# A change to a kernel

A Trainium2 kernel in Tile. Each change is traced through the code before it is run; then its result is given, and at the end why.

## The inputs

From the reference program:

~~~python
D_MODEL = 1024
BATCH = 1
SEQ = 256
DEPTH = 2
GRID_W = 64
CTX_LEN = 256
HEAD_DIM = 64
A_Q_HEADS = 16
A_KV_HEADS = 4
A_GROUP = A_Q_HEADS // A_KV_HEADS
WINDOW = 128
BLOCK = 128
B_HEADS = D_MODEL // (2 * HEAD_DIM)
N_EXPERTS = 16
N_GROUPS = 4
GROUP_SIZE = N_EXPERTS // N_GROUPS
TOP_K = 2
GROUP_SCORE_K = 2
D_EXPERT = D_MODEL // 2
ROPE_THETA = 10000.0
N_A_LAYERS = (DEPTH + 1) // 2
N_B_LAYERS = DEPTH // 2
DEEPNORM_ALPHA = (2 * DEPTH) ** 0.25
DEEPNORM_BETA = (8 * DEPTH) ** -0.25
LN_EPS = 1e-6
SUBLN_EPS = 1e-5
NEG_INF = -1e30
ATTN_SCALE = HEAD_DIM ** -0.5
kernel_name = "hybrid_swa_diffattn_sharedrouter_moe_dit"
F32 = jnp.float32
_drawn_inputs = setup_inputs
def setup_inputs(seed: int = 0) -> dict:
    key = jax.random.key(seed)
    ks = jax.random.split(key, 22)
    def nrm(k, shape, scale):
        return jax.random.normal(k, shape, F32) * scale
    D = D_MODEL
    qa = A_Q_HEADS * HEAD_DIM
    kva = A_KV_HEADS * HEAD_DIM
    dq = B_HEADS * 2 * HEAD_DIM
    return {
        "x": nrm(ks[0], (BATCH, SEQ, D), 1.0),
        "c": nrm(ks[1], (BATCH, D), 1.0),
        "ctx": nrm(ks[2], (BATCH, CTX_LEN, D), 1.0),
        "c_ctx": nrm(ks[3], (D,), 1.0),
        "w_ada": nrm(ks[4], (DEPTH, D, 6 * D), 0.5 * D ** -0.5),
        "b_ada": nrm(ks[5], (DEPTH, 6 * D), 0.02),
        "wqkv_a": nrm(ks[6], (N_A_LAYERS, D, qa + 2 * kva), D ** -0.5),
        "wo_a": nrm(ks[7], (N_A_LAYERS, qa, D), qa ** -0.5 * DEEPNORM_BETA),
        "sink_a": nrm(ks[8], (N_A_LAYERS, A_Q_HEADS), 0.5),
        "wqkv_b": nrm(ks[9], (N_B_LAYERS, D, 3 * dq), D ** -0.5),
        "wo_b": nrm(ks[10], (N_B_LAYERS, dq, D), dq ** -0.5 * DEEPNORM_BETA),
        "lambda_b": nrm(ks[11], (N_B_LAYERS, 4, HEAD_DIM), 0.1),
        "subln_b": 1.0 + nrm(ks[12], (N_B_LAYERS, 2 * HEAD_DIM), 0.02),
        "ln_attn_g": 1.0 + nrm(ks[13], (DEPTH, D), 0.02),
        "ln_attn_b": nrm(ks[14], (DEPTH, D), 0.02),
        "ln_ffn_g": 1.0 + nrm(ks[15], (DEPTH, D), 0.02),
        "ln_ffn_b": nrm(ks[16], (DEPTH, D), 0.02),
        "w_router": nrm(ks[17], (D, N_EXPERTS), D ** -0.5),
        "router_bias": nrm(ks[18], (N_EXPERTS,), 0.01),
        "w_gate": nrm(ks[19], (DEPTH, N_EXPERTS, D, D_EXPERT), D ** -0.5),
        "w_up": nrm(ks[20], (DEPTH, N_EXPERTS, D, D_EXPERT), D ** -0.5),
        "w_down": nrm(ks[21], (DEPTH, N_EXPERTS, D_EXPERT, D), D_EXPERT ** -0.5 * DEEPNORM_BETA),
    }
def setup_inputs(seed=0):
    import zlib
    import numpy as np
    out = dict(_drawn_inputs(seed))
    spreads = {}
    factors = {'b_ada': 3.048,
     'sink_a': 43.319,
     'lambda_b': 5.329,
     'subln_b': 113.424,
     'router_bias': 2.817}
    for name, (base, spread) in spreads.items():
        noise = np.random.default_rng([zlib.crc32(name.encode()), seed]).standard_normal(out[name].shape)
        drawn = base * np.exp(spread * noise) if base else spread * noise
        out[name] = __import__('jax').numpy.asarray(drawn.astype(out[name].dtype))
    for name, factor in factors.items():
        out[name] = (out[name] * factor).astype(out[name].dtype)
    return out
~~~

## The kernel

This version passes the check below. Parts that the changes do not touch are left out, as marked.

~~~python
import math
from contextlib import ExitStack
import concourse.bass as bass
import concourse.tile as tile
from concourse import mybir
from concourse.bass import ds
from concourse._compat import with_exitstack
FT = mybir.dt.float32
FR = mybir.dt.float32r
BF = mybir.dt.bfloat16
I32 = mybir.dt.int32
AF = mybir.ActivationFunctionType
OP = mybir.AluOpType
AX = mybir.AxisListType
D = 1024
NT = 4
# ... lines 17 to 32 left out
C_LOW = 1212
C_QM2 = 1340
# ... lines 35 to 39 left out
NCON = 1438
NPAR = 561
FIXED = (0, 1, 2), (7, 11, 15)
CAPS = (3, 2, 2, 5, 4, 3, 3, 3, 3, 2, 2, 2, 2, 2, 2, 2), (1, 1, 2, 5, 4, 3, 2, 1, 1, 1, 1, 1, 1, 1, 1, 1)
MOST = 16, 12
@with_exitstack
def backbone(ctx: ExitStack, tc: tile.TileContext, xin, cv, consts, params, w_ada, lnrows, wqkv_a, wo_a,
# ... lines 47 to 53 stand in the diff
    psum = ctx.enter_context(tc.tile_pool(name="psum", bufs=2, space=bass.MemoryType.PSUM))
    small = ctx.enter_context(tc.tile_pool(name="small", bufs=4))
    BANKS = {"b": 6, "tp": 2}
    def bank(tag="b"):
        return psum.tile([128, 512], FT, tag=tag, name=tag, bufs=BANKS[tag])
    def after(i, first, reason, wait=True):
        kind = mybir.DependencyClass.Sync if wait else mybir.DependencyClass.NoSync
        tc.add_manual_dep(i.ins, first.ins.name, mybir.DependencyInfo(kind, mybir.DependencyReason.DATA), reason=reason)
    def warm(n):
        if n:
            ps = bank()
            for _ in range(n):
                nc.tensor.matmul(ps[:, :128], ident, ident, start=True, stop=True)
    def show(name, ap):
        if dbg is not None and name in dbg:
            nc.gpsimd.dma_start(dbg[name], ap)
# ... lines 70 to 84 stand in the diff
    state = {"next": 0, "routed": False, "stop": 999, "behind": None}
    used, loads = {}, []
    pools = [[ring, RING, len(stream), None]]
    lent, lists = {}, {}
    def pump(most=99):
        while state["next"] < min(len(stream), state["stop"]) and most > 0:
            for p in pools:
                if p[1] and state["next"] < p[2]:
# ... lines 93 to 97 left out
            key = stream[state["next"]]
# ... lines 99 to 139 left out
    def widen(name, n, last, start=True):
# ... lines 141 to 148 left out
    con = keep.tile([128, NCON], FT, name="con")
    hpools, opools = [tc.tile_pool(name="hpool0", bufs=1)], [tc.tile_pool(name="opool0", bufs=1)]
    H0, O0 = hpools[0].__enter__(), opools[0].__enter__()
    cvr = O0.tile([16, 128], FT, name="cvr", bufs=1)
    X = keep.tile([128, NT, D], FT, name="X")
# ... lines 154 to 166 left out
    colt = par[:, 0:129]
# ... lines 168 to 172 left out
    ident = con[:, C_ID:C_ID + 128]
    ones = con[:, C_ONE:C_ONE + 128]
    tri = con[:, C_TRI:C_TRI + 128]
    mhalf = keep.tile([128, 1], FT, name="mhalf")
    nc.vector.memset(mhalf, -0.5)
    x2D = [tc.dram_tile([512 * 2 // (l + 1), 512], FT, name=f"x2_{l}") for l in range(2)]
# ... lines 179 to 184 stand in the diff
    nc.scalar.activation(sl, cvr, AF.Silu)
    pc = bank("tp")
    nc.tensor.transpose(pc[:, :16], sl, ident[:16, :16])
    for s in range(2):
        nc.vector.tensor_copy(cst[:, :, s], pc[:, 8 * s:8 * s + 8])
    lam = keep.tile([128, 8], FT, name="lam")
    lscr = O0.tile([128, 64], FT, name="lscr", bufs=1)
    nlam = lam[:, 5:6]
    subg = keep.tile([128, 1], FT, name="subg")
    nc.vector.tensor_scalar(subg, colt[:, 128:129], 1.0 - LAM_INIT, None, op0=OP.mult)
    def lambdas(behind):
        after(nc.vector.tensor_scalar(nsink, nsink, -1.0, None, op0=OP.mult), behind, "less urgent", False)
        for i in range(2):
            m = nc.vector.tensor_tensor(lscr, lamt[:, 128 * i:128 * i + 64], lamt[:, 128 * i + 64:128 * i + 128], op=OP.mult)
            after(m, behind, "less urgent", False)
            nc.vector.tensor_reduce(lam[:, i:i + 1], lscr, op=OP.add, axis=AX.X)
# ... lines 201 to 224 stand in the diff
        g = colt[:, 96 + 8 * l:104 + 8 * l]
        b = colt[:, 112 + 8 * l:120 + 8 * l]
        bt = small.tile([128, 2, 8], FT, name="bt", bufs=1)
# ... lines 228 to 238 stand in the diff
        eng.dma_start(t, src[None, :].to_broadcast([128, D]))
        return t
    def mod_bcast(H, l, z):
        return [row_bcast(H, l, v, z, f"h{i}") for i, v in enumerate((2, 4, 3))]
    def first_rows(H, l):
        return mod_bcast(H, l, 0) + [ln_bcast(H, l, 0, "h3")]
# ... lines 245 to 267 left out
    def project3(pool, ps, hi, lo, w, ts, k0=0, k1=8, between=None):
        steps, split, i = [], None, None
        for k in range(k0, k1):
# ... lines 271 to 283 left out
            steps = []
    def rope(pool, ps, dst, t, nh, both=None):
# ... lines 286 to 311 left out
    def attention_a(A, H, qT):
        kk = [A.tile([128, 4, 512], FR, name=f"kk{i}", bufs=1) for i in range(2)]
        va = A.tile([128, NT, 256], FT, name="va", bufs=1)
        idr = A.tile([128, 128], FR, name="idr", bufs=1)
        nc.scalar.activation(idr, ident, AF.Copy)
        todo = list(rest)
        def next_ada(n=1):
            for _ in range(n):
                if todo:
# ... lines 321 to 326 stand in the diff
            lo = [H.tile([128, 2, 512], FR, name=f"h{p}", bufs=1) for p in range(4)]
            sc = P.tile([128, 2, 8], FT, name="sc1", bufs=1)
            ts = list(range(NT))
            ps = [bank() for _ in ts]
            def scales(i):
                ada(A, 0, 2 + i)
                nc.vector.tensor_scalar(sc[:, :, 4 * i:4 * i + 4], modc[:, 0, :, 8 + 4 * i:12 + 4 * i], 1.0, None, op0=OP.add)
            def ready(k, split, _):
# ... lines 335 to 338 left out
            for i in range(2):
                ada(A, 0, i)
                project3(P, ps, hi, lo, weight("kva", i).rearrange("p (k n) -> p k n", k=4), ts, 4 * i, 4 * i + 4,
                         between=ready)
# ... lines 343 to 368 left out
            def between(s, k):
                if s == 0 and 0 < k < 5:
                    keys(k - 1)
                if k in (2, 4, 6):
                    next_ada()
            for s in range(2):
                ps = [bank() for _ in ts]
                project3(P, ps, hi, lo, weight("qkva", s).rearrange("p (k n) -> p k n", k=8), ts,
                         between=lambda k, *_: between(s, k))
# ... lines 378 to 384 left out
        with tc.tile_pool(name="core", bufs=1) as P:
            return heads_a(P, H, qT, kk, va, idr, next_ada, todo)
    def heads_a(P, H, qT, kk, va, idr, next_ada, todo):
# ... lines 388 to 405 left out
        class Unit:
# ... lines 407 to 436 left out
            def turn(self, kc):
                if kc >= self.nk // 128:
                    return
                pt = bank("tp")
                for g in range(4):
                    nc.tensor.transpose(pt[:, 128 * g:128 * g + 128], self.pr[g][:, 128 * kc:128 * kc + 128], ident)
                pT = P.tile([128, 512], FT, name="pT", bufs=8)
                if kc % 2:
                    nc.vector.tensor_copy(pT, pt)
                else:
                    nc.scalar.activation(pT, pt, AF.Copy)
                self.pT.append(pT)
# ... lines 449 to 472 left out
        for n, key in enumerate(order + [None]):
# ... lines 474 to 499 left out
    def attention_b(P, H, O, L, hi, lo, oT, ps):
        cm = tc.tile_pool(name="half0", bufs=1, side="right", reuse_waits="tile")
        top = tc.tile_pool(name="half1", bufs=1, reuse_waits="tile")
        G = P.tile([128, 2, D], FT, name="rows2", bufs=1)
        for i in range(2):
            nc.sync.dma_start(G[:, i], lnrows[0, 2 + i:3 + i, :].to_broadcast([128, D]))
        F = [cm.__enter__(), top.__enter__()]
# ... lines 507 to 515 left out
        later = []
        def between(s, k, i):
            if later and k >= (2 if s > 1 else 4):
                later.pop(0)(i)
            if s == 4 and k:
                update(k - 1, i)
            if s == 3 and k == 1:
                update(7, i)
            if s == 3 and k > 2 or s in (1, 5):
                heads.step(i)
            if s == 5 and k in (3, 5, 7):
                heads.step(i)
        def turn(i, s, t, q):
            pt = bank("tp")
            for j in range(4):
                tp = nc.tensor.transpose(pt[:, 128 * j:128 * j + 128], q[:, 128 * j:128 * j + 128], ident)
                after(tp, i, "less urgent", False)
            c = slice(128 * t, 128 * t + 128)
            for m in range(2):
                own, other = slice(64 * m, 64 * m + 64), slice(64 - 64 * m, 128 - 64 * m)
                src = pt[own].rearrange("p (j k) -> p j k", j=4)
                if s > 1:
                    x = kk[s % 2]
                    halves(src, x[own, :, m, c], x[other, :, m, c])
                    continue
                x = qh[s % 2]
                for r in (own, other):
                    nc.scalar.activation(x[r, :, m, c], src, AF.Copy, scale=SCALE)
                nc.vector.scalar_tensor_tensor(ql[s % 2][own, :, c], src, SCALE, x[own, :, m, c].bitcast(FT),
                                               op0=OP.mult, op1=OP.subtract)
        for s in SLICES:
            ts = list(range(NT if s > 1 else 2))
            if s != 2:
                ps = [bank() for _ in ts]
                project3(P, ps, hi, lo, weight("qkvb", s).rearrange("p (k n) -> p k n", k=8), ts,
                         between=lambda k, _, i, s=s: between(s, k, i))
# ... lines 552 to 567 left out
    def Heads(P, H, O, L, kk, qh, ql, vb, oT):
        state = {}
        class Unit:
# ... lines 571 to 581 left out
            def score(self, m, behind=None):
                ps = bank()
                f, j = self.f, self.h % 4
                own = slice(64 * m, 64 * m + 64)
# ... lines 586 to 602 left out
            def turn(self, behind=None):
                pt = bank("tp")
                for kc in range(4):
                    x = nc.tensor.transpose(pt[:, 128 * kc:128 * kc + 128], self.pr[:, 0, 128 * kc:128 * kc + 128], ident)
                    if behind:
                        after(x, behind, "less urgent", False)
                self.aT = P.tile([128, 512], FT, name="aT" if self.n < 8 else ("aT", "wh", "wl")[self.n % 3], bufs=2)
                nc.scalar.activation(self.aT, pt, AF.Copy)
# ... lines 611 to 621 left out
        def normed_heads(u, po):
# ... lines 623 to 634 left out
            def rest(behind=None):
                pt = bank("tp")
                for j in range(4):
                    x = nc.tensor.transpose(pt[:, 128 * j:128 * j + 128], od[:, j, :], ident)
                    if behind:
                        after(x, behind, "less urgent", False)
                nc.scalar.activation(oT[:, 4 * s:4 * s + 4, 128 * t:128 * t + 128],
                                     pt.rearrange("p (j k) -> p j k", j=4), AF.Copy, scale=subg)
            return rest
        keys = [(t, 4 * f + h) for f in range(2) for t in range(2) for h in range(4)]
        us, later = [], []
# ... lines 646 to 648 left out
        def steps():
# ... lines 650 to 665 left out
        walk = steps()
# ... lines 667 to 670 left out
        def rest():
            while "over" not in state:
                walk.send(None)
        def run(top):
            rows = first_rows(H, 1)
            for n in range(10, 16 + 3):
# ... lines 677 to 688 left out
                if n > 10:
                    r = us[n - 3].value()
                    if r:
                        later.append((n + 4, r))
            return rows, [r for _, r in later]
        Heads.step, Heads.rest, Heads.run = step, rest, run
        return Heads
    gates = [keep.tile([128, 2, NT], FT, name="gates")] * 2
    ixx = [keep.tile([128, 128], I32, name="ixx")] * 2
    ixy = [keep.tile([128, 128], I32, name="ixy")] * 2
    ixz = [keep.tile([128, 128], I32, name="ixz")] * 2
# ... lines 700 to 708 stand in the diff
        R = Router(P, l, nt)
        stats = {}
        def attended(t):
            z = t // 2
            if t == 2:
                rows[:3] = mod_bcast(H, l, 1)
            st = small.tile([128, 2, 6], FT, name="bst")
            placed = None
            for n in range(2):
                ps = bank()
                for k in range(8):
                    i = nc.tensor.matmul(ps, oT[:, k, 128 * t:128 * t + 128], w[n][:, k, :], start=k == 0, stop=k == 7)
                    if placed:
                        after(i, placed, "more urgent", False)
                        placed = None
                    if k == 1:
# ... lines 725 to 732 stand in the diff
                if n:
                    if t == 0:
                        R.sums()
                    R.turn(t, 0)
                elif t:
                    R.turn(t - 1, 1)
                    normalise(t - 1)
                tm = P.tile([128, 512], FT, name="tm", bufs=2)
                u = X[:, t, 512 * n:512 * n + 512]
                nc.vector.tensor_tensor(tm, ps, rows[0][:, 512 * n:512 * n + 512], op=OP.mult)
                i = nc.vector.scalar_tensor_tensor(u, u, ALPHA, tm, op0=OP.mult, op1=OP.add)
                nc.vector.bn_stats(st[:, n, :], u)
            if t == nt - 1:
# ... lines 746 to 752 stand in the diff
            stats[t] = r, nm, rows[1], rows[2]
            return R.scaled(t, r, nm)
        def normalise(t):
            r, nm, a2, b2 = stats.pop(t)
            x = X[:, t, :]
            h2 = P.tile([128, D], FT, name="h2", bufs=2)
            dst = x2D[l][256 * t:256 * t + 256, :].rearrange("(p s) d -> p s d", s=2)
            if t < nt - 1:
# ... lines 761 to 779 left out
            rows2(nc.gpsimd, slice(512, 768))
            rows2(nc.vector, slice(768, 1024), R.chose)
            nc.scalar.dma_start(dst[:, 1], h2[:, 512:])
        def last(behind):
            x = X[:, nt - 1, :]
            after(nc.vector.tensor_mul(x, x, g), behind, "less urgent", False)
            return nc.vector.tensor_add(x, x, b)
# ... lines 787 to 796 stand in the diff
            self.sel = P.tile([128, nt, 16], FT, name="r_sel", bufs=1)
            self.s = P.tile([128, nt, 16], FT, name="r_s", bufs=1)
            self.lists = bank()
            self.w = P.tile([128, nt // 2, 8, 32], FT, name="r_w", bufs=1)
            self.c = P.tile([128, nt // 2, 32], FT, name="r_c", bufs=1)
            self.off = {}
            self.pend = []
            self.turned = None
# ... lines 805 to 815 left out
        def sm(self, shape, name, dt=FT, bufs=1):
            return self.P.tile([128] + shape, dt, name="r_" + name, bufs=bufs)
# ... lines 818 to 828 left out
        def turn(self, t, n):
            z = t // 2
            hr = self.P.tile([128, 4, 128], FT, name="hr", bufs=2)
            pt = bank("tp")
            for j in range(4):
                self.turned = nc.tensor.transpose(pt[:, 128 * j:128 * j + 128],
                                                  X[:, t, 512 * n + 128 * j:512 * n + 128 * j + 128], ident)
            nc.scalar.activation(hr, pt.rearrange("p (j k) -> p j k", j=4), AF.Copy)
            def logits():
                if n == 0:
                    self.pl = bank()
                pl = self.pl
                for j in range(4):
                    self.logit = nc.tensor.matmul(pl[:, :16], hr[:, j, :], self.w[:, z, 4 * n + j, 0:16],
                                                  start=n == 0 and j == 0, stop=n == 1 and j == 3)
                if n:
                    r, o = self.off.pop(t)
                    nc.vector.scalar_tensor_tensor(self.s[:, t], pl[:, :16], r, o, op0=OP.mult, op1=OP.add)
                    nc.scalar.activation(self.s[:, t], self.s[:, t], AF.Sigmoid)
            self.pend.append(logits)
# ... lines 849 to 857 left out
        def choose(self, t):
            sm = self.sm
# ... lines 860 to 864 left out
            bm = sm([4, 4], "bm")
            nc.vector.scalar_tensor_tensor(bm, rk, 1.5, bg, op0=OP.is_lt, op1=OP.mult)
            gs = sm([1, 4], "gs")
            nc.vector.tensor_reduce(gs[:, 0], bm, op=OP.add, axis=AX.X)
            gr = self.ranks(gs, 1, "g")
            gsel = sm([4], "gsel")
            nc.vector.tensor_scalar(gsel, gr[:, 0], 0.5, None, op0=OP.is_lt)
            gb = gsel[:, :, None].to_broadcast([128, 4, 4])
# ... lines 873 to 884 stand in the diff
            after(i, self.logit if t == self.nt - 1 else self.turned, "more urgent", False)
# ... lines 886 to 891 stand in the diff
                after(i, behind, "less urgent", False)
            ai = sm([2], "ai", I32)
            with nc.allow_low_precision("whole numbers below 8192"):
                nc.vector.tensor_reduce(ai, aw, op=OP.add, axis=AX.X)
            rc = sm([2, 2], "rc", I32)
            nc.vector.tensor_scalar(rc[:, 0], ai, 6, None, op0=OP.arith_shift_right)
            nc.vector.tensor_scalar(rc[:, 1], ai, 63, None, op0=OP.bitwise_and)
            rcf = sm([2, 2], "rcf")
            nc.vector.tensor_copy(rcf, rc)
            for k in range(2):
                oh = sm([2, 128], "oh", bufs=2)
                nc.vector.tensor_scalar(oh[:, 0], con[:, C_I64:C_I64 + 128], rcf[:, 1, k:k + 1], None, op0=OP.is_equal)
                v = C_V + 2 * t + k
                self.lastop = nc.vector.tensor_scalar(oh[:, 1], con[:, C_I128:C_I128 + 128], rcf[:, 0, k:k + 1],
# ... lines 906 to 911 stand in the diff
            return placed
        def weights(self, t, selk):
            sm = self.sm
            sw = sm([2, 16], "sw")
            after(nc.vector.tensor_mul(sw, selk, self.s[:, None, t, :].to_broadcast([128, 2, 16])), self.lastop,
                  "more urgent", False)
            sk = sm([2], "sk")
            nc.vector.tensor_reduce(sk, sw, op=OP.add, axis=AX.X)
# ... lines 920 to 923 left out
        def finish(self, last):
            l, nt = self.l, self.nt
            pl = self.lists[:, :128]
            nx = 24
            wide = "p (e c) -> p e c"
            own = slice(7, None, 4) if l else slice(0, 3)
            pl = pl.rearrange(wide, c=8)[:, own, :]
            ax, ay, az = [lists["fix"][:, i] for i in range(3)]
            nc.vector.tensor_scalar(ay.rearrange(wide, c=8), pl, con[:, C_HM1:C_HM1 + 1], None, op0=OP.add)
            ix = nc.vector.tensor_scalar(ax, ay, 0xffff - 1024, None, op0=OP.bitwise_and)
# ... lines 934 to 956 stand in the diff
                return x[:, :, None].to_broadcast([128, 16, 16])
            iota = con[:, C_I128:C_I128 + 128]
            key, b, q = sm([16], "key"), sm([16, 16], "before"), sm([16], "place")
            i = nc.vector.tensor_add(key, cnt, con[:, C_PREF:C_PREF + 16])
            after(i, behind, "less urgent", False)
            nc.vector.memset(key[:, own], -16.0)
            nc.vector.tensor_tensor(b, each(key), of(key), op=OP.is_gt)
            nc.vector.tensor_reduce(q, b, op=OP.add, axis=AX.X)
# ... lines 965 to 967 left out
            units = sm([16], "units")
            nc.vector.tensor_copy(units[:, 0:3], v[:, 0, own])
            nc.vector.memset(v[:, 0, own], 0.0)
            nc.vector.tensor_copy(v[:, 1], iota[:, :16])
            for i in range(2):
                nc.vector.tensor_tensor(cc, b, each(v[:, i]), op=OP.mult)
                with nc.allow_low_precision("whole numbers up to 16"):
                    nc.vector.tensor_reduce(lists["act"][:, i], cc, op=OP.add, axis=AX.X)
# ... lines 976 to 981 stand in the diff
            nc.vector.tensor_scalar(w, w, 8.0, con[:, C_M8:C_M8 + 1], op0=OP.mult, op1=OP.add)
            nc.vector.tensor_scalar(m, iota, w, None, op0=OP.is_equal)
            p2 = bank()
# ... lines 985 to 997 stand in the diff
            nc.vector.tensor_copy(chf, ch)
            nc.vector.tensor_sub(chf, chf, con[:, C_ST + 16 * l:C_ST + 16 * l + 16])
            nc.vector.tensor_tensor(over, units, con[:, C_CAP + 16 * l:C_CAP + 16 * l + 16], op=OP.is_gt)
            nc.vector.tensor_mul(chf, chf, over)
# ... lines 1002 to 1008 stand in the diff
        for i in range(4):
            b = H.tile([128, D], FT, name=f"h{i}")
            bufs[i], bufs[4 + i] = b[:, :512], b[:, 512:]
        scat = []
        def gather(dst, ix):
            nc.gpsimd.indirect_dma_start(
                out=dst, out_offset=None, in_=x2D[l], in_offset=bass.IndirectOffsetOnAxis(ap=ix, axis=0),
# ... lines 1016 to 1024 left out
        def gate_up(ph, xT, wg, sg, between=None):
# ... lines 1026 to 1034 left out
        def turn(hh, hT, n=2):
            pt = bank("tp")
            for j in range(n):
                nc.tensor.transpose(pt[:, 128 * j:128 * j + 128], hh[:, 128 * j:128 * j + 128], ident)
            nc.vector.tensor_copy(hT[:, :128 * n], pt[:, :128 * n])
# ... lines 1040 to 1055 left out
        def down_end(py, ix, y, inside=False):
            nc.vector.tensor_copy(y, py)
            scatter(y, yD[l], ix, inside)
        def down(py, hT, wd, ix, y, inside=False):
# ... lines 1060 to 1062 left out
        def gate_up32(ph, xT, wg, sg, between=None):
# ... lines 1064 to 1086 left out
        def reach(i, behind=None):
            if 3 <= i < 16:
                t = lists["now"][i] = P.tile([1, 2, 1], I32, name="now", bufs=6)
                x = nc.vector.tensor_copy(t, lists["act"][0:1, :, i - 3:i - 2])
                if behind:
                    after(x, behind, "not yet", False)
        steps = [(i, c, 2 * c + 1 < CAPS[l][i]) for i in range(16) for c in range((CAPS[l][i] + 1) // 2)]
        last = {i: k for k, (i, _, _) in enumerate(steps)}
        most = MOST[l]
        ends = [k for k, (i, _, _) in enumerate(steps) if k == last[i] and (i == most - 1 or i >= most and i % 2)]
        def fetch(k):
# ... lines 1098 to 1118 stand in the diff
            y = P.tile([128, 512], FT, name="y", bufs=2)
            if whole:
                down(bank(), hT, wd, col(1, i, c), y)
            else:
                down32(bank(), hT, wd, col(2, i, c), y)
        def released(k, what):
            i = steps[k][0]
            if k == last[i]:
                for key in [("gu", l, i, 0), ("gu", l, i, 1)] if what == "gu" else [("dn", l, i)]:
                    done(*key)
        def prefetch(k):
            with tc.high_priority(100):
                i, c, _ = steps[k]
# ... lines 1132 to 1137 left out
        def run(ks, xT):
            for k in ks:
                pending = k > ks[0]
                first(k, xT, pending)
                if k < ks[-1]:
                    xT = P.tile([128, 4, 128], FT, name="xT", bufs=2)
                    load_x(bufs[(k + 1) % 8], xT)
                if pending:
                    second(k - 1)
                yield k
            turn(sg, hT, 2 if steps[ks[-1]][2] else 1)
            second(ks[-1])
# ... lines 1150 to 1157 stand in the diff
            if extra and steps[k][:2] == (3, 0):
                extra()
        next(walk, None)
        released(ends[0], "dn")
        for a, b in zip(ends, ends[1:]):
            ks = range(a + 1, b + 1)
            for k in ks:
                prefetch(k)
            xT = P.tile([128, 4, 128], FT, name="xT", bufs=2)
# ... lines 1167 to 1175 left out
        for p in reversed(pools):
            for _ in range(min(p[1], 3 - len(final))):
                final.append(p[0].tile([128, 4096], FT, tag="w", name="w"))
        def beyond(i):
            n = nc.values_load(lists["over"][0:1, i:i + 1], min_val=0,
                               max_val=8 - CAPS[l][i] // 2)
            with tc.If(n > 0):
# ... lines 1183 to 1192 left out
                with tc.For_i(0, n, 1) as c:
# ... lines 1194 to 1197 left out
                    xT = P.tile([128, 4, 128], FT, name="xT", bufs=2)
# ... lines 1199 to 1207 left out
    def gain2(mr, G, z, behind=None):
        first = None
        for h in range(2):
            pg = bank()
            for j in range(4):
                r = 48 * z + 40 + 4 * h + j
                i = nc.tensor.matmul(pg[:, 128 * j:128 * j + 128], ident[:96, r:r + 1].to_broadcast([96, 128]),
                                     mr, start=True, stop=True)
                if behind:
                    after(i, behind, "less urgent")
                first = first or i
            nc.scalar.activation(G[:, z, 512 * h:512 * h + 512], pg, AF.Copy)
        return first
    def last_rows():
        G = ring.tile([128, 4096], FT, tag="w", name="w").rearrange("p (i d) -> p i d", i=4)
# ... lines 1223 to 1225 left out
    def ahead_of_combine():
        F = X[:, 2:4].rearrange("p t d -> p (t d)")
        G, dg, mr = F[:, :D], F[:, D:D + 512].rearrange("p (t k c) -> p t k c", t=2, k=2), F[:96, D + 512:D + 640]
# ... lines 1229 to 1235 left out
    class Combine:
        def __init__(self, P, l, nt, prepared=None):
# ... lines 1238 to 1247 left out
            mr = P.tile([96, 128], FT, name="mr", bufs=1)
# ... lines 1249 to 1264 left out
        def tile(self, t, plain=False):
            Y, g2 = self.Y[t], self.G[:, t // 2]
            st = small.tile([128, 2, 6], FT, name="bst")
            for q in range(2):
                c = slice(512 * q, 512 * q + 512)
                ps = bank()
                for k in range(2):
                    nc.tensor.matmul(ps, self.dg[:, t, k], Y[:, k, c], start=k == 0, stop=k == 1)
                tm = self.P.tile([128, 512], FT, name="tm", bufs=2)
                nc.vector.tensor_mul(tm, ps, g2[:, c])
                u = X[:, t, c]
                nc.vector.scalar_tensor_tensor(u, u, ALPHA, tm, op0=OP.mult, op1=OP.add)
                nc.vector.bn_stats(st[:, q, :], u)
            mv = small.tile([128, 2], FT, name="bmv")
            nc.vector.bn_aggr(mv, st.rearrange("p a b -> p (a b)"))
            r, p = rstd_of(mv[:, 1:2], 1e-6, 1, True)
            self.pows[t] = p
            if plain:
                return mv[:, 0:1], r
            nm = small.tile([128, 1], FT, name="nmr")
            nc.vector.scalar_tensor_tensor(nm, mv[:, 0:1], -1.0, r, op0=OP.mult, op1=OP.mult)
            x = X[:, t, :]
            nc.scalar.activation(x, x, AF.Identity, scale=r, bias=nm)
# ... lines 1288 to 1324 left out
        ps = []
# ... lines 1326 to 1342 left out
        pair(1, 1, 2)
        product(1, 0, 2)
        pair(1, 2, 4)
        product(1, 2, 8)
        return ps
# ... lines 1348 to 1354 stand in the diff
            c = slice(512 * q, 512 * q + 512)
            return X[:, t, c], G[:, 0, c], G[:, 1, c], c
        def store(t, q):
            x, _, _, c = column(t, q)
            (nc.scalar if q else nc.sync).dma_start(out[128 * t:128 * t + 128, c], x)
        x, g, b, _ = column(0, 1)
        nc.gpsimd.tensor_mul(x, x, g)
        after(nc.gpsimd.tensor_add(x, x, b), C.pows[1], "more urgent", False)
        store(0, 1)
        for q in range(2):
            x, g, b, _ = column(1, q)
            nc.vector.scalar_tensor_tensor(x, x, mean, g, op0=OP.subtract, op1=OP.mult)
        for q in range(2):
            x, g, b, _ = column(1, q)
            nc.vector.scalar_tensor_tensor(x, x, r, b, op0=OP.mult, op1=OP.add)
            store(1, q)
        x, g, b, _ = column(0, 0)
        nc.vector.tensor_mul(x, x, g)
        nc.vector.tensor_add(x, x, b)
        store(0, 0)
    H = H0
    oT = O0.tile([128, 8, 512], FT, name="oT")
    with tc.tile_pool(name="atta", bufs=1) as P:
        rows = attention_a(P, H, oT)
# ... lines 1379 to 1385 stand in the diff
    show("n0", nch[0])
    show("ixx0", ixx[0])
# ... lines 1388 to 1394 stand in the diff
            hi = [H.tile([128, 2, 512], FR, name=f"h{p}") for p in range(4)]
            lo = [L.tile([128, 2, 512], FR, name=f"lo{p}") for p in range(4)]
            with tc.tile_pool(name="comb0", bufs=1) as P:
                ps = combine(P, hi, lo)
            show("x2", X)
            oT = X[:, 2:4, :].rearrange("p t d -> p (t d)").rearrange("p (j k) -> p j k", j=8)
            with tc.tile_pool(name="attb", bufs=1, reuse_waits="tile") as P:
# ... lines 1402 to 1414 stand in the diff
    hpools[0].__exit__(None, None, None)
def _consts():
    import numpy as np
    f = np.float32
    c = np.zeros((128, NCON), f)
# ... lines 1420 to 1452 left out
def _layout(x, c, ctx, c_ctx, w_ada, b_ada, wqkv_a, wo_a, sink_a, wqkv_b, wo_b, lambda_b, subln_b,
# ... lines 1454 to 1458 left out
    def rows(v):
# ... lines 1460 to 1493 left out
~~~

## The check

Each version is built for the chip and then run in the instruction-level simulator with its race detector on. The run must end, and the outputs must be finite and agree with the reference within bounds. A version can fail by a data race, a semaphore race, a deadlock, NaN or inf, wrong values, a read of memory that it has not written, or a refusal by the build. The simulator fills memory that was never written with NaN and refuses most reads of bytes that still belong to an earlier tile. Tile gives a tile its slot at its first write; tiles of one tag take their slots in the order in which the code first writes them, while other ready work may be reordered; a deadlock over slots is found when the kernel is built.

## Change 1, to the kernel above

~~~diff
--- before.py
+++ after.py
@@ -47,7 +47,7 @@
              wqkv_b, wo_b, w_gu, w_dn, out, dbg=None):
     nc = tc.nc
     RING, WIDE, WMIX, WMOE, DEEP, EARLY = 2, 3, 2, (2, 1), 2, 1
-    WARM = 10, 3, 20
+    WARM = 20
     WIDE2, WIDE3, WIDE4 = 2, 2, 2
     keep = ctx.enter_context(tc.tile_pool(name="keep", bufs=1))
     ring = ctx.enter_context(tc.tile_pool(name="ring", bufs=RING))
@@ -70,15 +70,16 @@
     stream = []
     stream += [("ada", 0, 2), ("ada", 0, 0), ("kva", 0), ("ada", 0, 3), ("ada", 0, 1), ("kva", 1), ("qkva", 0),
                ("qkva", 1)]
-    rest = [("ada", 0, s) for s in range(4, 12)] + [("ada", 1, s) for s in range(12)]
-    stream += rest + [("woa", 0), ("woa", 1)]
+    rest = [("ada", 0, s) for s in range(4, 12)] + [("ada", 1, s) for s in range(3)]
+    spare = [("ada", 1, s) for s in range(3, 10)], [("ada", 1, s) for s in range(10, 12)]
+    stream += rest + [("woa", 0), ("woa", 1)] + spare[0]
     SLICES = (2, 4, 0, 3, 1, 5)
     def experts(l):
         return [k for i in range(16) for k in (("gu", l, i, 0), ("gu", l, i, 1), ("dn", l, i))]
     stream += experts(0)
     for s in SLICES:
         stream.append(("qkvb", s))
-    stream += [("wob", 0), ("wob", 1)]
+    stream += [("wob", 0), ("wob", 1)] + spare[1]
     stream += experts(1)
     where = {"kva": wqkv_a[2].rearrange("p (h n) -> h p n", h=2), "ada": w_ada, "qkva": wqkv_a, "woa": wo_a, "gu": w_gu, "dn": w_dn, "qkvb": wqkv_b, "wob": wo_b}
     ready = {}
@@ -179,6 +180,9 @@
     yD = [tc.dram_tile([2048, 512], FT, name=f"y_{l}") for l in range(2)]
     modD = [tc.dram_tile([96, 128], FT, name=f"mod{l}") for l in range(2)]
     modc = keep.tile([128, 2, 2, 48], FT, name="modc")
+    nc.vector.memset(modc, 0.0)
+    pick = keep.tile([128, 2, 2], FT, name="pick")
+    nc.vector.tensor_reduce(pick, ident.rearrange("p (h k r) -> p h r k", h=2, k=2)[:, :, 0:2, :], op=OP.add, axis=AX.X)
     cst = O0.tile([128, 8, 32], FT, name="cst")
     nc.vector.memset(cst, 0.0)
     sl = O0.tile([16, 128], FT, name="sl", bufs=1)
@@ -201,24 +205,33 @@
         nc.scalar.activation(lam[:, 2:4], lam[:, 0:2], AF.Exp)
         nc.vector.tensor_sub(lam[:, 4:5], lam[:, 2:3], lam[:, 3:4])
         nc.vector.tensor_scalar(lam[:, 5:6], lam[:, 4:5], LAM_INIT, -1.0, op0=OP.add, op1=OP.mult)
-    def ada(P, l, s):
+    def ada_sums(l, s):
         w = weight("ada", l, s).rearrange("p (k n) -> p k n", k=8)
         ps = bank()
-        for k in range(8):
-            c = k % 4
-            nc.tensor.matmul(ps[32 * c:32 * c + 32, :], cst[:, k, :], w[:, k, :], start=k < 4, stop=k >= 4,
-                             tile_position=(0, 32 * c))
+        first = None
+        for i in range(4):
+            for c in range(4):
+                h, k = c // 2, 4 * (c % 2) + i
+                x = nc.tensor.matmul(ps[32 * c:32 * c + 32, :256], cst[:, k, :], w[:, k, 256 * h:256 * h + 256],
+                                     start=i == 0, stop=i == 3, tile_position=(0, 32 * c))
+                first = first or x
         done("ada", l, s)
-        tmp = P.tile([128, 512], FT, name="adat", bufs=1)
-        nc.scalar.activation(tmp, ps, AF.Copy)
-        p2 = bank("tp")
-        for j in range(4):
-            nc.tensor.transpose(p2[:, 128 * j:128 * j + 128], tmp[:, 128 * j:128 * j + 128], ident)
-        b = colt[:, 48 * l + 4 * s:48 * l + 4 * s + 4]
-        m = small.tile([128, 2, 4], FT, name="adam")
-        nc.vector.tensor_reduce(m, p2.rearrange("p (j c r) -> p r j c", j=4, c=4)[:, 0:2], op=OP.add, axis=AX.X)
-        nc.vector.tensor_add(modc[:, l, :, 4 * s:4 * s + 4], m, b[:, None, :].to_broadcast([128, 2, 4]))
-    def mod_rows(P, l):
+        return ps, first, x
+    def ada_columns(P, l, s, ps, behind=None):
+        tmp = P.tile([128, 256], FT, name="adat", bufs=2)
+        nc.scalar.activation(tmp, ps[:, :256], AF.Copy)
+        for j in range(2):
+            nc.tensor.matmul(ps[:, 256 + 4 * j:260 + 4 * j], tmp[:, 128 * j:128 * j + 128],
+                             pick.rearrange("p h r -> p (h r)"), start=True, stop=True)
+        b = colt[:, 48 * l + 4 * s:48 * l + 4 * s + 4].rearrange("p (h j) -> p h j", h=2)
+        for z in range(2):
+            i = nc.vector.tensor_tensor(modc[:, l, z, 4 * s:4 * s + 4].rearrange("p (h j) -> p h j", h=2),
+                                        ps[:, 256:264].rearrange("p (j h r) -> p r h j", j=2, h=2)[:, z], b, op=OP.add)
+            if behind:
+                after(i, behind, "less urgent", False)
+    def ada(P, l, s):
+        ada_columns(P, l, s, ada_sums(l, s)[0])
+    def mod_fold(l):
         m = modc[:, l]
         sc2 = m[:, :, 32:40]
         nc.vector.tensor_scalar(sc2, sc2, 1.0, None, op0=OP.add)
@@ -228,11 +241,13 @@
         nc.vector.tensor_mul(bt, sc2, b[:, None, :].to_broadcast([128, 2, 8]))
         nc.vector.tensor_add(m[:, :, 24:32], m[:, :, 24:32], bt)
         nc.vector.tensor_mul(sc2, sc2, g[:, None, :].to_broadcast([128, 2, 8]))
+    def mod_rows(P, l, rows=slice(0, 96)):
+        m = modc[:, l]
         pt = bank("tp")
         nc.tensor.transpose(pt[:96, :128], m.rearrange("p z c -> p (z c)"), ident)
         mr = P.tile([96, 128], FT, name="mr", bufs=1)
         nc.vector.tensor_copy(mr, pt[:96, :128])
-        nc.gpsimd.dma_start(modD[l], mr)
+        nc.gpsimd.dma_start(modD[l][rows], mr[rows])
     def row_bcast(pool, l, v, z, name, eng=nc.gpsimd):
         t = pool.tile([128, D], FT, name=name, bufs=1)
         src = modD[l][48 * z + 8 * v:48 * z + 8 * v + 8, :].rearrange("a b -> (a b)")
@@ -321,6 +336,7 @@
                     _, l, s = todo.pop(0)
                     ada(A, l, s)
                     if s == 11:
+                        mod_fold(l)
                         mod_rows(A, l)
         with tc.tile_pool(name="proj", bufs=1) as P:
             hi = [P.tile([128, 2, 512], FR, name=f"hi{p}", bufs=1) for p in range(4)]
@@ -700,9 +716,30 @@
     nch = [keep.tile([128, 16], I32, name="nch")] * 2
     lists["act"] = con[:, C_M0:C_M0 + 32].bitcast(I32).rearrange("p (a e) -> p a e", a=2)
     lists["now"] = {}
+    lists["cnt"], lists["pls"] = keep.tile([128, 16], FT, name="cnt"), keep.tile([128, 128], FT, name="pls")
     lists["fix"] = con[:, C_M1:C_M1 + 72].bitcast(I32).rearrange("p (a c) -> p a c", a=3)
     lists["over"] = con[:, C_M0 + 32:C_M0 + 49].bitcast(I32)
     def mix_out(P, H, l, oT, name, nt, rows, late=()):
+        todo = list(spare[l])
+        def more(n, behind=None):
+            i = j = None
+            ends = []
+            for _ in range(min(n, len(todo))):
+                _, m, s = todo.pop(0)
+                ps, x, j = ada_sums(m, s)
+                i = i or x
+                ends.append((m, s, ps))
+            if i and behind:
+                after(i, behind, "later", False)
+            def rest(behind=None):
+                for m, s, ps in ends:
+                    ada_columns(P, m, s, ps, behind)
+                    if s == 9:
+                        mod_fold(m)
+                        mod_rows(P, m)
+                    if s == 11:
+                        mod_rows(P, m, slice(40, 48))
+            return j, rest
         w = [weight(name, n).rearrange("p (k n) -> p k n", k=8) for n in range(2)]
         g = rows[3]
         b = ln_bcast(P, l, 1, "lnb")
@@ -725,8 +762,10 @@
                         R.flush()
                         if n and t:
                             R.choose(t - 1)
-                    if n and t and k == 5:
-                        placed = R.place(t - 1)
+                            if not l:
+                                more(1, R.logit)[1]()
+                    if n == 0 and t > 1 and k == 5:
+                        placed = R.place(t - 2)
                 if t == 0 and n == 0:
                     for r in late:
                         r()
@@ -746,7 +785,7 @@
                 done(name, 0)
                 done(name, 1)
             mv = small.tile([128, 2], FT, name="bmv")
-            nc.vector.bn_aggr(mv, st.rearrange("p a b -> p (a b)"))
+            R.aggr = nc.vector.bn_aggr(mv, st.rearrange("p a b -> p (a b)"))
             r = rstd_of(mv[:, 1:2], 1e-6, 1)
             nm = small.tile([128, 1], FT, name="nmr")
             nc.vector.scalar_tensor_tensor(nm, mv[:, 0:1], -1.0, r, op0=OP.mult, op1=OP.mult)
@@ -787,10 +826,15 @@
         for t in range(nt):
             i = attended(t)
         R.turn(nt - 1, 1)
+        R.place(nt - 2, R.aggr)
         R.flush()
         normalise(nt - 1)
-        R.place(nt - 1)
+        x, ends = more(2, R.logit)
+        R.place(nt - 1, None, x, lambda placed: more(1, placed))
+        ends(R.lastop)
         R.finish(last)
+        more(len(todo), R.counted)[1](R.fixed)
+        return R
     class Router:
         def __init__(self, P, l, nt):
             self.P, self.l, self.nt = P, l, nt
@@ -873,12 +917,12 @@
             sel = self.sel
             nc.vector.scalar_tensor_tensor(sel[:, t].rearrange("p (g i) -> p g i", i=4), rk, 1.5, gb,
                                            op0=OP.is_lt, op1=OP.mult)
-            selk = sm([2, 16], "selk")
+            selk = sm([2, 16], "selk", bufs=2)
             for k in range(2):
                 self.chose = nc.vector.scalar_tensor_tensor(selk[:, k].rearrange("p (g i) -> p g i", i=4), rk, float(k), gb,
                                                op0=OP.is_equal, op1=OP.mult)
             self.chosen = selk
-        def place(self, t, behind=None):
+        def place(self, t, behind=None, pe=None, fill=None):
             sm, sel, selk = self.sm, self.sel, self.chosen
             pos = bank()
             i = nc.tensor.matmul(pos[:, :16], ident, con[:, C_E512:C_E512 + 16], start=True, stop=False)
@@ -886,6 +930,9 @@
             for u in range(t):
                 nc.tensor.matmul(pos[:, :16], ones, sel[:, u, :], start=False, stop=False)
             placed = nc.tensor.matmul(pos[:, :16], tri, sel[:, t, :], start=False, stop=True)
+            if pe:
+                after(placed, pe, "later", False)
+            pe, ends = fill(placed) if fill else (None, None)
             aw = sm([2, 16], "aw")
             i = nc.vector.tensor_mul(aw, selk, pos[:, None, :16].to_broadcast([128, 2, 16]))
             if behind:
@@ -906,6 +953,10 @@
                                                       con[:, v:v + 1], op0=OP.is_equal, op1=OP.mult)
                 i = nc.tensor.matmul(self.lists[:, :128], oh[:, 0], oh[:, 1], start=t == 0 and k == 0,
                                      stop=t == self.nt - 1 and k == 1)
+                if pe:
+                    after(i, pe, "later", False)
+            if ends:
+                ends(self.lastop)
             if t < self.nt - 1:
                 self.weights(t, selk)
             self.last = t, selk
@@ -934,23 +985,33 @@
             pcount = bank()
             for t in range(nt):
                 i = nc.tensor.matmul(pcount[:, :16], ones, self.sel[:, t, :], start=t == 0, stop=t == nt - 1)
-            cnt = self.sm([16], "cnt")
+            cnt = lists["cnt"]
             after(nc.vector.tensor_copy(cnt, pcount[:, :16]), self.lastop, "more urgent", False)
             cc = self.sm([16, 16], "cc", bufs=1)
             nc.vector.tensor_tensor(cc, cnt[:, :, None].to_broadcast([128, 16, 16]),
                                     con[:, None, C_C32:C_C32 + 16].to_broadcast([128, 16, 16]), op=OP.is_gt)
             with nc.allow_low_precision("whole numbers up to 16"):
                 after(nc.vector.tensor_reduce(nch[l], cc, op=OP.add, axis=AX.X), ix, "more urgent", False)
-            pls = self.sm([128], "pls", bufs=1)
+            pls = lists["pls"]
             nc.vector.tensor_copy(pls, self.lists[:, :128])
             pz = bank()
-            nc.tensor.matmul(pz[:, :nx].rearrange(wide, c=8), con[:, C_LOW:C_LOW + 128],
-                             pls.rearrange(wide, c=8)[:, own, :], start=True, stop=True)
-            i = nc.vector.tensor_scalar(az, pz[:, :nx], 2.0, con[:, C_QM2:C_QM2 + 1], op0=OP.mult, op1=OP.add)
-            self.active(cnt, cc, pls, last(i), own)
+            self.counted = nc.tensor.matmul(pz[:, :nx].rearrange(wide, c=8), con[:, C_LOW:C_LOW + 128],
+                                            pls.rearrange(wide, c=8)[:, own, :], start=True, stop=True)
+            i = self.fixed = nc.vector.tensor_scalar(az, pz[:, :nx], 2.0, con[:, C_QM2:C_QM2 + 1], op0=OP.mult, op1=OP.add)
+            last(i)
             self.weights(*self.last)
-        def active(self, cnt, cc, pls, behind, own):
-            sm, l = self.sm, self.l
+        def active(self, room, behind):
+            l, used = self.l, [0, 0]
+            cnt, pls = lists["cnt"], lists["pls"]
+            own = slice(7, None, 4) if l else slice(0, 3)
+            def sm(shape, name, dt=FT):
+                n = math.prod(shape)
+                i = 0 if n > 128 else 1
+                v = room[i][:, used[i]:used[i] + n]
+                used[i] += n
+                v = v.bitcast(dt) if dt != FT else v
+                return v.rearrange("p (a b) -> p a b", a=shape[0]) if len(shape) > 1 else v
+            cc = sm([16, 16], "cc")
             def each(x):
                 return x[:, None, :].to_broadcast([128, 16, 16])
             def of(x):
@@ -976,6 +1037,7 @@
             pt = bank("tp")
             nc.tensor.transpose(pt[:, :128], pls, ident)
             lT, m, w = sm([128], "lT"), sm([128], "move"), sm([1], "where")
+            l2 = sm([128], "l2")
             nc.scalar.activation(lT, pt[:, :128], AF.Copy)
             nc.vector.tensor_mul(key, q, con[:, C_E8:C_E8 + 16])
             nc.vector.tensor_reduce(w, key, op=OP.add, axis=AX.X)
@@ -985,13 +1047,13 @@
             nc.tensor.matmul(p2[:, :128], lT, m, start=True, stop=True)
             nc.vector.tensor_scalar(ixy[l], p2[:, :128], con[:, C_HM1:C_HM1 + 1], None, op0=OP.add)
             nc.vector.tensor_scalar(ixx[l], ixy[l], 0xffff - 1024, None, op0=OP.bitwise_and)
-            nc.vector.tensor_copy(lT, p2[:, :128])
+            nc.vector.tensor_copy(l2, p2[:, :128])
             pz = bank()
-            nc.tensor.matmul(pz[:, :128], con[:, C_LOW:C_LOW + 128], lT, start=True, stop=True)
+            nc.tensor.matmul(pz[:, :128], con[:, C_LOW:C_LOW + 128], l2, start=True, stop=True)
             done = nc.vector.tensor_scalar(ixz[l], pz[:, :128], 2.0, con[:, C_QM2:C_QM2 + 1], op0=OP.mult, op1=OP.add)
             i = nc.vector.tensor_copy(units[:, 3:16], lists["act"][:, 0, 0:13])
             after(i, done, "less urgent", False)
-            over, ch, chf = sm([16], "over"), sm([16], "chunks", I32), sm([16], "chunksf")
+            over, ch, chf = key, sm([16], "chunks", I32), sm([16], "chunksf")
             nc.vector.tensor_scalar(chf, units, 1.0, None, op0=OP.add)
             nc.vector.tensor_copy(ch, chf)
             nc.vector.tensor_scalar(ch, ch, 1, None, op0=OP.arith_shift_right)
@@ -1002,7 +1064,7 @@
             nc.vector.tensor_copy(lists["over"][:, 0:16], chf)
             with nc.allow_low_precision("whole numbers up to 128"):
                 nc.vector.tensor_reduce(lists["over"][:, 16:17], chf, op=OP.add, axis=AX.X)
-    def moe(P, H, l, extra=None):
+    def moe(P, H, l, R, extra=None):
         ntok = 512 // (l + 1)
         AHEAD = 5
         bufs = [None] * 8
@@ -1098,21 +1160,22 @@
             if k < len(steps):
                 i, c, _ = steps[k]
                 gather(bufs[k % 8], col(0, i, c))
-        for k in range(AHEAD):
+        own = len([k for k in steps if k[0] < 3])
+        for k in range(own):
             fetch(k)
         widen(f"wide{2 * l + 1}", WMOE[l], ("dn", l, 15))
         xT = P.tile([128, 4, 128], FT, name="xT", bufs=2)
-        warm(WARM[0])
         begun = load_x(bufs[0], xT)
         hT = P.tile([128, 256], FT, name="hT", bufs=1)
         sg = P.tile([128, 256], FT, name="sg", bufs=1)
         nc.scalar.activation(sg, con[:, :256], AF.Copy, scale=0.0)
-        warm(WARM[1])
+        def between():
+            R.active([P.tile([128, 512], FT, name="y", bufs=2) for _ in range(2)], begun)
         def first(k, xT, pending):
             i, c, whole = steps[k]
             wg = [weight("gu", l, i, h) for h in range(2)]
-            between = (lambda: turn(sg, hT, 2 if steps[k - 1][2] else 1)) if pending else None
-            (gate_up if whole else gate_up32)(bank(), xT, wg, sg, between)
+            turned = lambda: turn(sg, hT, 2 if steps[k - 1][2] else 1)
+            (gate_up if whole else gate_up32)(bank(), xT, wg, sg, turned if pending else None if k else between)
         def second(k):
             i, c, whole = steps[k]
             wd = weight("dn", l, i)
@@ -1150,8 +1213,13 @@
         main = range(0, ends[0] + 1)
         walk = run(main, xT)
         for k in main:
+            if k == 0:
+                next(walk)
+                for j in range(own, AHEAD):
+                    fetch(j)
             prefetch(k)
-            next(walk)
+            if k:
+                next(walk)
             if k:
                 released(k - 1, "dn")
             released(k, "gu")
@@ -1348,7 +1416,7 @@
     def final(P, prepared):
         C = Combine(P, 1, 2, prepared)
         G = last_rows()
-        warm(WARM[2])
+        warm(WARM)
         C.tile(0)
         mean, r = C.tile(1, True)
         def column(t, q):
@@ -1379,7 +1447,7 @@
     show("oT", oT)
     widen("wide0", WMIX, ("dn", 0, 15))
     with tc.tile_pool(name="mixa", bufs=1) as P:
-        mix_out(P, H, 0, oT, "woa", NT, rows)
+        R = mix_out(P, H, 0, oT, "woa", NT, rows)
     opools[0].__exit__(None, None, None)
     show("x1", X)
     show("g0", gates[0])
@@ -1388,7 +1456,7 @@
     show("ixy0", ixy[0])
     state["stop"] = stream.index(("dn", 0, 15)) + 1 + EARLY
     with tc.tile_pool(name="moe0", bufs=1) as P:
-        moe(P, H, 0)
+        moe(P, H, 0, R)
     narrow()
     with tc.tile_pool(name="opool1", bufs=1) as O:
         with tc.tile_pool(name="lpool1", bufs=1) as L:
@@ -1402,13 +1470,13 @@
                 rows, late = attention_b(P, H, O, L, hi, lo, oT, ps)
         widen("wide4", WIDE4, ("dn", 1, 15))
         with tc.tile_pool(name="mixb", bufs=1) as P:
-            mix_out(P, H, 1, oT, "wob", 2, rows, late)
+            R = mix_out(P, H, 1, oT, "wob", 2, rows, late)
         show("oT1", oT)
     show("x3", X)
     state["routed"] = True
     prepared = ahead_of_combine()
     with tc.tile_pool(name="moe1", bufs=1) as P:
-        moe(P, H, 1, prepared[2])
+        moe(P, H, 1, R, prepared[2])
     narrow()
     with tc.tile_pool(name="comb1", bufs=1) as P:
         final(P, prepared)
~~~

### Trace

1. Hunks in order.
- `WARM` becomes a scalar; two `warm` calls in `moe` go.
- Stream: `rest` is cut to 11 keys; `spare[0]` (layer 1, s=3..9) follows woa, `spare[1]` (s=10,11) follows wob.
- New `memset(modc)`, new keep tile `pick` [128,2,2].
- `ada` splits into `ada_sums` (bank "b", columns :256) and `ada_columns` (columns 256:264, tile `adat` bufs=2).
- `mod_rows` splits off `mod_fold` and gains `rows`.
- `cnt`, `pls` move to keep; `more` is added in `mix_out`.
- `place(t-1)` at n=1,k=5 becomes `place(t-2)` at n=0,k=5; `place(nt-2, R.aggr)` follows the loop; `selk` bufs=2.
- `place` gains `pe`, `fill`; `active` moves into `moe`, scratch in two "y" tiles; `l2` added; `over = key`.
- `moe` fetches `own` steps first, the rest after step 0.

2. `pick`. The ident column is 64h+32k+r; summing over k gives pick[p,h,r]=1 for p=64h+r and p=64h+32+r, r in 0,1. In `ada_sums`, quadrant c has h=c//2 and k=4(c%2)+i, so quadrants 0,1 hold the two K halves of output columns 0:256, quadrants 2,3 those of 256:512. The pick matmul gives out[m,(h r)] = tmp[64h+r,128j+m]+tmp[64h+32+r,128j+m], output column 256h+128j+m, that is chunk 2h+j. The destination `(h j)` of `4 * s:4 * s + 4` is 2h+j, and the source view `p r h j` at r=z matches. The arithmetic equals the old reduction.

3. PSUM flags in that bank. Four groups interleave, each in its own quadrant with `start=i == 0`; the Trainium skill, PSUM — Partial Sum Buffer, states that groups in different quadrants of one bank are independent. All tiles are row 0. The pick matmuls carry `start=True` and clear the bank's bits, but they read `tmp`, which depends on the copy of `ps[:, :256]`, which follows the last sums. j=1 clears bits only; the data of j=0 stays. The add takes one PSUM input. `tmp` is fully written from 128 partitions by 256 columns.

4. Count of `more` calls, layer 0 (nt=4, seven keys). `more(1)` at n=1,k=1 for t=1,2,3 takes s=3,4,5; `more(2)` takes 6,7; the fill takes 8; the last call takes 9, which runs `mod_fold(1)` and `mod_rows`. In program order 8's columns, then 6,7's, then 9's precede the fold, which touches 24:40 (s=6..9). Columns 40:48 are still the memset zeros, so the transpose reads written bytes. Layer 1: `more(2)` takes 10,11, `ends` stores rows 40:48; z=1 rows 88:96 stay zero, and with nt=2 only z=0 is used. The fill and last call find `todo` empty and return None and a no-op. The loads inside `gain2`'s callers are left out.

5. Does `place` see the selection of its own tile? It reads `sm, sel, selk = self.sm, self.sel, self.chosen`, and `choose` sets `self.chosen = selk`. Layer 0: choose(0) at t=1,n=1,k=1; place(0) at t=2,n=0,k=5, before choose(1) at t=2,n=1: right. place(1) at t=3,n=0 follows choose(1): right. choose(2) at t=3,n=1; then `R.turn(3, 1)`, `R.place(2, R.aggr)`, `R.flush()`, `normalise(3)`. choose(3) is not among the printed lines before place(2); `R.chose` is used in the last branch of `normalise`, whose body is left out, and s[:,3] exists only after the flush. So place(2) gets tile 2's `selk`. Layer 1: choose(0) at t=1, place(0) after the loop: the same. `bufs=2` covers the delayed `weights(t, selk)` read.

6. Manual edges. place(2) has `after(i, self.logit if t == self.nt - 1 else self.turned)`: turned is tile 3's transposes, written earlier in the code; they need X[:,3], written before `bn_aggr`. `aw` behind `R.aggr` points backward too. In place(nt-1): `placed` after sums 7; sums 8's first matmul after `placed`; lists matmuls after sums 8's last. `after(i, self.lastop)` for the columns: those read ps 8, not lists. `finish`: sums 9 after `counted`, columns after `fixed`. Every edge points to an instruction written earlier, so no data cycle forms.

7. Bank slots, tag "b", 6 slots, at the end of layer 0. `lists` is held to `finish`. Then `pl` of tile 3 (released by logits), sums 6, sums 7, `pos`, sums 8. Sums 6, 7, 8 are held until `lastop` of place(3), which needs only `pos`. Live together: lists, 6, 7, pos, 8 = 5. `pos` is freed at `aw`. `pcount` and `pz` come after, and their waits resolve at `lastop`. In `attended`: lists, ps, pl, pos, ada, earlier ps: 6, each but lists freed by work that needs no later bank. `adat` is first written in code order 8, 6, 7; each is freed by its pick matmuls. 6 of 6 suffices.

8. Weight slots. `more` at t=1 needs ("ada",1,3) while both woa halves are held until t=3. `RING` is 2, and `widen("wide0", WMIX, ("dn", 0, 15))` adds 2 slots before `mix_out`, giving at least 4: two for woa, at least two to stream ada. Which pool `pump` picks and when is left out. In layer 1 the ada keys are asked for after `done(name, 1)`.

9. Space. Keep grows by 16+64+512 bytes padded; `adat` is 2×1 KiB as before in A, new 2 KiB plus `mr` 512 bytes in mixa and mixb, against `active`'s scratch leaving those pools. The total cannot be formed.

10. `active` in `moe`. It reads `cnt`, `pls` (keep, written in `finish`), `con`, and its own `sm`; no tile of the closed mix pool appears in printed lines. room[0] takes tiles above 128 elements: cc 256 + before 256 = 512, exactly full. room[1]: key 16, place 16, units 16, lT 128, move 128, where 1, l2 128, chunks 16, chunksf 16 = 465, leaving 47 for lines 965 to 967. `v` is indexed `v[:, 0]`, `v[:, 1]` over 16 columns, 32 elements, giving 497. Anything else there is left out. `over = key` overwrites key after its last read into `w`. Both "y" slots are taken during step 0 and released when `active` ends; second(0) needs "y" afterwards, and `active` does not wait on it. Banks of tag "b": the gate bank plus p2, pz.

11. Reads of the lists. `own` counts steps with i<3: layer 0 caps 3,2,2 give 2+1+1=4; layer 1 gives 3. Those are fetched first; `col` is left out, the split of `lists["fix"]` written in `finish` fitting i<3. Steps own..4 are fetched after `next(walk)`, which runs first(0) and hence `active`, the writer of `ixx`. `None if k else between` parses so that k=0 gets `between`; layer 1 step 0 goes through `gate_up32`, which takes that argument. prefetch(0) now follows step 0; k=1 onward keeps the old order. `load_x(bufs[1])` reads a fetched buffer.

12. No printed line yields a fault. The riskiest new accesses are the carved scratch in room[1], closed by the count 497 of 512, and the full transpose of `modc[:, 1]` at s=9, closed by `nc.vector.memset(modc, 0.0)`. Residual risk lies in SBUF space and weight-slot order, both in lines left out. The version is expected to pass.

Verdict before the run: it passes the check (chance of passing: 66 in 100).

### Result

The version deadlocked.

~~~text
DeadlockException: Deadlock detected!
Tile tp_3169 (needed by I-3170, InstMatmult from kernel.py::1082) is waiting for a slot of tag 'tp' (without tag= or offset=, a tile's tag is its name) of pool 'psum' (bufs=2); all of that tag's slots are held by tp_3100, tp_3133.
If the tiles on a line above must be live at the same time, raise bufs= for their tag or give some of them another tag.
  line 1558, in kernel: with tile.TileContext(nc) as tc:
~~~

## Trying a fix

The message says that `tp_3169`, for a matmul at line 1082, finds both "tp" slots held by `tp_3100` and `tp_3133`. Line 1082 falls in a left-out part after `gather`, so it is likely `load_x(bufs[1], xT)`; the holders are then likely `load_x(bufs[0], xT)` and the `pls` transpose of `active`. Two slots would do if their readers could write `xT` and the "y" scratch. The likely block is bytes: `cst` lives in `O0`, closed after layer 0's `mix_out`, but `spare[1]` moves slices 10 and 11 to layer 1, where `ada_sums` still reads `cst`. Its release waits for those matmuls, which follow all of `moe0`, whose tiles need its space. A repair can give layer 1 its own operand. Keeping 16 columns and refilling a finished "tm" slot costs less than 1 KiB in `keep`.

~~~diff
--- before.py
+++ after.py
@@ -184,5 +184,5 @@
     pick = keep.tile([128, 2, 2], FT, name="pick")
     nc.vector.tensor_reduce(pick, ident.rearrange("p (h k r) -> p h r k", h=2, k=2)[:, :, 0:2, :], op=OP.add, axis=AX.X)
-    cst = O0.tile([128, 8, 32], FT, name="cst")
+    cst = lists["cst"] = O0.tile([128, 8, 32], FT, name="cst")
     nc.vector.memset(cst, 0.0)
     sl = O0.tile([16, 128], FT, name="sl", bufs=1)
@@ -192,4 +192,6 @@
     for s in range(2):
         nc.vector.tensor_copy(cst[:, :, s], pc[:, 8 * s:8 * s + 8])
+    lists["silu"] = keep.tile([128, 8, 2], FT, name="silu")
+    nc.vector.tensor_copy(lists["silu"], cst[:, :, 0:2])
     lam = keep.tile([128, 8], FT, name="lam")
     lscr = O0.tile([128, 64], FT, name="lscr", bufs=1)
@@ -213,5 +215,5 @@
             for c in range(4):
                 h, k = c // 2, 4 * (c % 2) + i
-                x = nc.tensor.matmul(ps[32 * c:32 * c + 32, :256], cst[:, k, :], w[:, k, 256 * h:256 * h + 256],
+                x = nc.tensor.matmul(ps[32 * c:32 * c + 32, :256], lists["cst"][:, k, :], w[:, k, 256 * h:256 * h + 256],
                                      start=i == 0, stop=i == 3, tile_position=(0, 32 * c))
                 first = first or x
@@ -830,4 +832,9 @@
         R.flush()
         normalise(nt - 1)
+        if l:
+            wide = P.tile([128, 512], FT, name="tm", bufs=2)[:, :256]
+            nc.vector.memset(wide, 0.0)
+            lists["cst"] = wide.rearrange("p (k n) -> p k n", k=8)
+            nc.vector.tensor_copy(lists["cst"][:, :, 0:2], lists["silu"])
         x, ends = more(2, R.logit)
         R.place(nt - 1, None, x, lambda placed: more(1, placed))
~~~

After the patch the last reader of `cst` is in layer 0's `mix_out`, before `O0` closes, so its bytes free without any instruction of `moe`. Layer 1 reads a "tm" tile: 256 of 512 columns, zeroed and then given the same 16 values. Its slot frees after `attended`, with no later printed "tm" user. `keep` grows by 64 bytes. A space total, the order of weight slots or the moved `active` could still hide a second fault. Chance of passing: 77 in 100.

The patched version passed the check.

The run confirms that giving layer 1 its own operand removes the deadlock, though not which left-out lines stalled or which tile lay on the bytes of `cst`, which the message does not name; the tie to `load_x` was a guess at them. The patched version was not run on a chip. The patch cures the fault for the check and keeps every part of the change. It costs 64 bytes in `keep`, a memset and two copies, and layer 1's memset has to wait for a "tm" slot.

## Why change 1 failed

The rule is the builder's: Tile releases a tile only after all its accessors, and a tile placed on the same bytes in a later pool waits for that release, even if the earlier pool has been closed. Before the change every `ada` ran inside `attention_a`, so the last read of `cst` came before `opools[0].__exit__(None, None, None)` and nothing after that exit held its bytes.

On a chip. The build stops while the instructions are being ordered, so no program exists and nothing reaches a chip.

The trace in hindsight. Step 8 followed the weights of the moved `ada_sums`, but no step asked which pool holds its other operand, `cst`. Step 4 followed the late call, "Layer 1: `more(2)` takes 10,11", and checked only `modc` and `modD`. Three printed lines decide the point: `cst = O0.tile(...)`, `opools[0].__exit__(None, None, None)` after the `mixa` block, and `mix_out(P, H, 1, ...)` below that exit. Step 10 applied this very test to `active` ("no tile of the closed mix pool appears") but not to `ada_sums`.

Step 6 concluded "Every edge points to an instruction written earlier, so no data cycle forms". That holds for the manual edges, but the wait for the release of `cst` points forward, to matmuls written after layer 0's `moe`. Step 12's "No printed line yields a fault" is therefore false. The counts of steps 4, 10 and 11 (seven keys, 465, `own` 4 and 3) recount correctly, and the patched version keeps that code.

To carry over. When a change moves a call to a later phase, look up the pool of every tile that the called function reads or writes, including tiles it takes from the enclosing scope. Where the pool's exit comes before the new call site, check that no tile that must be written before that call comes from a later pool that can be placed on the closed pool's bytes. A "waiting for a slot" message may name a tag that is only downstream of such a read.
